# A change to a kernel

A Trainium2 kernel in Tile. Each change is traced through the code before it is run; then its result is given, and at the end why.

## The inputs

From the reference program:

~~~python
D_MODEL = 1024
BATCH = 1
SEQ = 1024
DEPTH = 1
GRID_W = 64
CTX_LEN = 256
GLA_HEADS = 4
GLA_DK = 64
GLA_DV = 128
GLA_WIDTH = GLA_HEADS * GLA_DV
GATE_RANK = 16
GATE_NORMALIZER = 16.0
CHUNK = 64
POOL_WINDOWS = (2, 4, 8, 16)
POOL_GROUP = 128
POOL_WIDTH = POOL_GROUP * len(POOL_WINDOWS)
MIX_WIDTH = GLA_WIDTH + POOL_WIDTH
Q_COLS = GLA_HEADS * GLA_DK
K_COLS = GLA_HEADS * GLA_DK
V_COLS = GLA_WIDTH
G_COLS = GLA_WIDTH
A_COLS = 2 * GATE_RANK
P_COLS = POOL_WIDTH
OFF_K = Q_COLS
OFF_V = OFF_K + K_COLS
OFF_G = OFF_V + V_COLS
OFF_A = OFF_G + G_COLS
OFF_P = OFF_A + A_COLS
IN_COLS = OFF_P + P_COLS
N_GROUPS = 4
EXPERTS_PER_GROUP = 8
N_EXPERTS = N_GROUPS * EXPERTS_PER_GROUP
TOP_K_INNER = 2
D_EXPERT = 256
EPS = 1e-6
kernel_name = "hybrid_gla_pool_hmoe_prefix_dit"
_drawn_inputs = setup_inputs
def setup_inputs(seed: int = 0) -> dict:
    key = jax.random.key(seed)
    ks = jax.random.split(key, 24)
    f32 = jnp.float32
    def nrm(k, shape, s):
        return jax.random.normal(k, shape, f32) * s
    D = D_MODEL
    return {
        "x": nrm(ks[0], (BATCH, SEQ, D), 1.0),
        "c": nrm(ks[1], (BATCH, D), 1.0),
        "ctx": nrm(ks[2], (BATCH, CTX_LEN, D), 1.0),
        "c_ctx": nrm(ks[3], (D,), 1.0),
        "w_ada": nrm(ks[4], (DEPTH, D, 6 * D), D ** -0.5),
        "b_ada": nrm(ks[5], (DEPTH, 6 * D), 0.02),
        "norm1_g": 1.0 + nrm(ks[6], (DEPTH, D), 0.02),
        "w_in": nrm(ks[7], (DEPTH, D, IN_COLS), D ** -0.5),
        "w_decay": nrm(ks[8], (DEPTH, 2, GATE_RANK, GLA_HEADS * GLA_DK), GATE_RANK ** -0.5),
        "b_decay": nrm(ks[9], (DEPTH, 2, GLA_HEADS * GLA_DK), 0.1),
        "gla_norm_g": 1.0 + nrm(ks[10], (DEPTH, GLA_DV), 0.02),
        "w_pool": nrm(ks[11], (DEPTH, len(POOL_WINDOWS), POOL_GROUP, POOL_GROUP), POOL_GROUP ** -0.5),
        "pool_scale": 1.0 + nrm(ks[12], (DEPTH, POOL_WIDTH), 0.02),
        "w_out": nrm(ks[13], (DEPTH, MIX_WIDTH, D), MIX_WIDTH ** -0.5),
        "norm2_g": 1.0 + nrm(ks[14], (DEPTH, D), 0.02),
        "w_router_group": nrm(ks[15], (DEPTH, D, N_GROUPS), D ** -0.5),
        "w_router_expert": nrm(ks[16], (DEPTH, D, N_EXPERTS), D ** -0.5),
        "w_expert_in": nrm(ks[17], (DEPTH, N_EXPERTS, D, 2 * D_EXPERT), D ** -0.5),
        "w_expert_out": nrm(ks[18], (DEPTH, N_EXPERTS, D_EXPERT, D), D_EXPERT ** -0.5),
        "final_norm_g": 1.0 + nrm(ks[19], (D,), 0.02),
    }
def setup_inputs(seed=0):
    import zlib
    import numpy as np
    out = dict(_drawn_inputs(seed))
    spreads = {}
    factors = {}
    for name, (base, spread) in spreads.items():
        noise = np.random.default_rng([zlib.crc32(name.encode()), seed]).standard_normal(out[name].shape)
        drawn = base * np.exp(spread * noise) if base else spread * noise
        out[name] = __import__('jax').numpy.asarray(drawn.astype(out[name].dtype))
    for name, factor in factors.items():
        out[name] = (out[name] * factor).astype(out[name].dtype)
    return out
~~~

## The kernel

This version passes the check below. Parts that the changes do not touch are left out, as marked.

~~~python
from contextlib import ExitStack
import concourse.bass as bass
import concourse.tile as tile
from concourse import mybir
from concourse.bass import ds
from concourse._compat import with_exitstack
F32 = mybir.dt.float32
F32R = mybir.dt.float32r
BF = mybir.dt.bfloat16
I32 = mybir.dt.int32
U32 = mybir.dt.uint32
AF = mybir.ActivationFunctionType
OP = mybir.AluOpType
AX = mybir.AxisListType
PSUM = bass.MemoryType.PSUM
DRAM = bass.MemoryType.DRAM
P = 128
D = 1024
NT = 8
NCT = 2
# ... lines 21 to 31 stand in the diff
NXB = 3
BIG = 1.0e6
O_ID, O_MF, O_MB, O_CF, O_CB, O_DM, O_LE, O_IO = (128 * j for j in range(8))
O_TRI = 1024
O_IND = 1152
O_SEL = 1154
# ... lines 38 to 44 stand in the diff
    import numpy as np
    s = np.arange(P)[:, None]
    t = np.arange(P)[None, :]
    c = np.zeros((P, N_CST), np.float32)
    half = P // 2
    c[:, O_ID:O_ID + P] = s == t
    c[:, O_MF:O_MF + P] = ((s <= t).astype(np.float32) - (s < half)) / 16.0
    c[:, O_MB:O_MB + P] = ((s >= t).astype(np.float32) - (s >= half)) / 16.0
    c[:, O_CF:O_CF + P] = (s > t) / 16.0
    c[:, O_CB:O_CB + P] = (s < t) / 16.0
    c[:, O_DM:O_DM + P] = 1.0 + (s == t)
    c[:, O_LE:O_LE + P] = s <= t
    c[:, O_IO:O_IO + P] = t
    c[:, O_TRI:O_TRI + P] = s < t
    c[:half, O_IND] = 1.0 / 16.0
    c[half:, O_IND + 1] = 1.0 / 16.0
    for j in range(4):
        c[32 * j, O_SEL + j] = 1.0
        c[32 * j, O_S2] = 1.0
        c[32 * j + 1, O_S2 + 1] = 1.0
# ... lines 65 to 70 stand in the diff
        lo = w // 2
        hi = w - 1 - lo
        cnt = []
        for n in (16, 64):
            i = np.arange(n)
            cnt.append(np.clip(i + hi + 1, 0, n) - np.clip(i - lo, 0, n))
        inv[g] = 1.0 / (cnt[0][:, None] * cnt[1][None, :]).astype(np.float32)
    return c, inv.reshape(4, 1024)
def row_bcast(ap_row, n, parts=P):
    return bass.AP(tensor=ap_row.tensor, offset=ap_row.offset, ap=[[0, parts], [1, n]])
@with_exitstack
def hybrid_layer(ctx, tc, x, c, ctx_in, c_ctx, w_ada, b_ada, norm1_g, w_in, w_decay, b_decay, gla_norm_g,
                 w_pool, pool_scale, w_out, norm2_g, w_rg, w_re, w_e_in, w_e_out, final_g, cst_d, inv_d, out,
                 dbg=None):
    nc = tc.nc
    ve, sc, gp, te, sy = nc.vector, nc.scalar, nc.gpsimd, nc.tensor, nc.sync
    def dump(name, ap):
        if dbg is not None and name in dbg:
            sy.dma_start(dbg[name], ap)
    x = x[0]
    ctx_in = ctx_in[0]
    w_ada = w_ada[0]
    b_ada = b_ada[0]
    w_in = w_in[0]
    w_out = w_out[0]
    w_e_in = w_e_in[0]
    w_e_out = w_e_out[0]
    out = out[0]
    const = ctx.enter_context(tc.tile_pool(name="const", bufs=1))
    dram = ctx.enter_context(tc.tile_pool(name="scratch", bufs=1, space=DRAM))
    kvb_d = [dram.tile([P, 1280], F32, name=f"kvb_d{i}") for i in range(NT)]
    g_d = [dram.tile([P, 512], F32, name=f"g_d{i}") for i in range(NT)]
    mod_d = dram.tile([4096], F32, name="mod_d")
    h2_d = dram.tile([D, D], F32, name="h2_d")
    x2_d = dram.tile([D, D], F32, name="x2_d")
    tab_d = dram.tile([P, NX, 4], I32, name="tab_d")
    cst = const.tile([P, N_CST], F32, name="cst")
    ident = cst[:, O_ID:O_ID + P]
    phx = ExitStack()
    xp = phx.enter_context(tc.tile_pool(name="xp", bufs=4, side="right"))
    cc = xp.tile([16, P], F32, name="cc", bufs=1)
    vec = xp.tile([28, P], F32, name="vec", bufs=1)
    cT = const.tile([P, 8, 32], F32, name="cT")
    Acol = const.tile([P, 2, 8], F32, name="Acol")
    Scol = const.tile([P, 2, 8], F32, name="Scol")
    vcol = const.tile([P, 28], F32, name="vcol")
    n1col, pscol, shcol, sccol = vcol[:, 0:8], vcol[:, 8:12], vcol[:, 12:20], vcol[:, 20:28]
    sel2 = const.tile([P, 2], F32, name="sel2")
    mhalf = const.tile([P, 8], F32, name="mhalf")
    tri = const.tile([P, P], BF, name="tri")
    ones = const.tile([P, P], BF, name="ones")
    wr = const.tile([P, 8, 36], F32, name="wr")
    mle = cst[:, O_LE:O_LE + P].bitcast(I32)
    gnb = const.tile([P, P], F32, name="gnb")
    sc.dma_start(cc[0:8], c.rearrange("b (k p) -> (b k) p", p=P))
    sc.dma_start(cc[8:16], c_ctx.rearrange("(k p) -> k p", p=P))
    sy.dma_start(cst[:, 0:P], cst_d[:, 0:P])
    sy.dma_start(sel2, cst_d[:, O_S2:O_S2 + 2])
    sc.dma_start(vec[0:8], norm1_g.rearrange("b (k p) -> (b k) p", p=P))
    sc.dma_start(vec[8:12], pool_scale.rearrange("b (k p) -> (b k) p", p=P))
    sc.dma_start(vec[12:28], b_ada[0:2048].rearrange("(k p) -> k p", p=P))
    gp.memset(mhalf, -0.5)
    gp.memset(cT, 0.0)
    gp.memset(ones, 1.0)
    def rms_rstd(dst, ss, n, width):
        ve.tensor_scalar(dst, ss, 1.0 / width, EPS, op0=OP.mult, op1=OP.add)
        gp.tensor_tensor(dst, dst, mhalf[:, :n], OP.pow)
    def split(hi, lo, src):
        sc.activation(hi, src, AF.Copy)
        ve.tensor_tensor(lo, src, hi.bitcast(F32), OP.subtract)
    def bank(pool, tag, bufs):
        return pool.tile([P, 512], F32, name="ps_" + tag, tag=tag, bufs=bufs)
# ... lines 143 to 172 left out
    def tokproj(dst, hs, w, ks=range(8)):
        (ah, al), (bh, bl) = hs, w
        for k in ks:
            te.matmul(dst, lhsT=ah[:, k], rhs=bh[k], start=(k == 0), stop=False)
            te.matmul(dst, lhsT=ah[:, k], rhs=bl[k], start=False, stop=False)
            te.matmul(dst, lhsT=al[:, k], rhs=bh[k], start=False, stop=(k == 7))
    with tc.tile_pool(name="pp", bufs=2) as pp, tc.tile_pool(name="psP", bufs=1, space=PSUM) as psP:
# ... lines 180 to 183 left out
        def x_tile(i):
            xs = xts[i]
            junk = xp.tile([P, D], BF, name="junk", bufs=1)
# ... lines 187 to 189 left out
            rms_rstd(rstd, ss, 1, float(D))
            ve.tensor_scalar(xs, xs, rstd, None, op0=OP.mult)
            for b in range(2):
                pt = bank(psP, "tr", 2)
                for j in range(4):
                    k = 4 * b + j
                    te.transpose(pt[:, j * P:(j + 1) * P], xs[:, k * P:(k + 1) * P], ident)
                dst = hall[:, 4 * b:4 * b + 4, i * P:(i + 1) * P]
                src = pt.rearrange("p (j t) -> p j t", j=4)
                if b:
                    ve.tensor_copy(dst, src)
                else:
                    sc.activation(dst, src, AF.Copy)
# ... lines 203 to 205 left out
        pc = bank(psP, "ad", 1)
        te.transpose(pc[:, 0:16], cc, ident[:16, :16])
        te.transpose(pc[:, 16:44], vec, ident[:28, :28])
        ve.tensor_copy(cT[:, :, 0:2], pc[:, 0:16].rearrange("p (t k) -> p k t", t=2))
        ve.tensor_copy(vcol, pc[:, 16:44])
        ve.tensor_scalar(sccol, sccol, 1.0, None, op0=OP.add)
# ... lines 212 to 217 left out
        def ada_cols(kp):
            acc = bank(psP, "ad", 1)
# ... lines 220 to 226 left out
            m = bank(psP, "md", 1)
# ... lines 228 to 250 left out
        def pool_out(acc, half):
            for g in range(4):
                dst = mix[:, 4 + g, half * 512:(half + 1) * 512]
                if g % 2:
                    ve.tensor_copy(dst, acc[g])
                else:
                    sc.activation(dst, acc[g], AF.Copy)
        acc = [bank(psP, f"acc{g}", 1) for g in range(4)]
# ... lines 259 to 282 left out
        gpool = phg.enter_context(tc.tile_pool(name="gp", bufs=2, side="right"))
        wg, wg_steps = load_split(gpool, [(1024, 1536)], "wg")
        acc = [bank(psP, f"acc{g}", 1) for g in range(4)]
# ... lines 286 to 291 left out
    sy.dma_start(cst[:, P:], cst_d[:, P:])
    sc.dma_start(gnb, row_bcast(gla_norm_g[0], P))
    ve.tensor_copy(tri, cst[:, O_TRI:O_TRI + P])
    def pool_group(g):
        w = (2, 4, 8, 16)[g]
        lo = w // 2
        src = mix[:, 4 + g, :]
# ... lines 299 to 306 left out
        gp.tensor_copy(cur[:, :, lo:lo + 64], src.rearrange("p (r c) -> p r c", c=64))
        bufs = [b, a]
# ... lines 309 to 335 left out
        gp.tensor_tensor(src, y, src, OP.subtract)
# ... lines 337 to 342 left out
    with tc.tile_pool(name="psG", bufs=1, space=PSUM) as psG:
        arow = [None]
        def ada_row(g, k):
            if k == 0:
                arow[0] = bank(psG, "ad", 2)
# ... lines 348 to 359 left out
        for i in range(NT):
            hs = tile_split(i)
            pg = bank(psG, "mm", 3)
# ... lines 363 to 365 left out
            ve.tensor_tensor(gs.rearrange("p (h d) -> p h d", h=H), gs.rearrange("p (h d) -> p h d", h=H),
                             gnb[:, None, :].to_broadcast([P, H, P]), OP.mult)
# ... lines 368 to 373 left out
    smain = phs.enter_context(tc.tile_pool(name="smain", bufs=1, side="right"))
# ... lines 375 to 391 left out
    X = smain.tile([P, NT + NCT, 3, H], F32, name="X")
# ... lines 393 to 395 left out
    def dir_bcast(ap):
        return ap.rearrange("p (h d) -> p h d", h=H)[:, :, None, :].to_broadcast([P, H, 2, 64])
    def state_step(lo, n, i, prev, last):
        q = slice(lo, lo + 64)
        nxt = St[q, n % 2]
        if not last:
            for h in range(H):
                ve.scalar_tensor_tensor(nxt[:, h], prev[:, h], X[q, i, 2, h:h + 1], dS[q, i, h],
                                        op0=OP.mult, op1=OP.add)
        if i < NT:
            ve.tensor_tensor(dS[q, i], prev, X[q, i, 0, :][:, :, None].to_broadcast([64, H, P]), OP.mult)
        return nxt
    with tc.tile_pool(name="kv", bufs=2) as kv, tc.tile_pool(name="psK", bufs=1, space=PSUM) as psK:
        order = [8, 9] + list(range(NT))
        proj = {}
        st = {}
        def k_proj(n):
            hs = tile_split(order[n])
            pk = bank(psK, "pk", 2)
            tokproj(pk[:, 0:288], hs, wka)
            st[n] = dict(hs=hs, pk=pk)
        def v_proj(n, ks):
            if ks[0] == 0:
                st[n]["pv"] = bank(psK, "pv", 2)
            tokproj(st[n]["pv"], st[n]["hs"], wv, ks)
        def decay_in(n):
# ... lines 422 to 426 left out
            pa = bank(psK, "pa", 1)
            te.transpose(pa[0:33, 0:P], aext, ident)
            aT = s["aT"] = kv.tile([33, P], F32, name="aT")
            ve.tensor_copy(aT, pa[0:33, 0:P])
        def decay(n):
            s = st[n]
            pz = bank(psK, "pz", 1)
# ... lines 434 to 439 left out
            ve.scalar_tensor_tensor(la, pz, 0.0, t1, op0=OP.min, op1=OP.subtract)
        def cumulate(n):
# ... lines 442 to 445 left out
            pb = bank(psK, "pb", 1)
            for d, o in enumerate((O_MF, O_MB) if lat else (O_CF, O_CB)):
                te.matmul(hview(pb)[:, :, d, :], lhsT=cst[:, o:o + P], rhs=hview(la)[:, :, d, :],
                          start=True, stop=True)
            psm = bank(psK, "pa", 1)
            for h in range(H):
                te.matmul(psm[:, 2 * h:2 * h + 2], lhsT=la[:, h * P:(h + 1) * P], rhs=cst[:, O_IND:O_IND + 2],
# ... lines 453 to 457 left out
            sc.activation(X[0:64, i, 0:2, :], pss[0:64], AF.Exp)
            sc.activation(X[64:P, i, 0, :], pss[64:P, 1], AF.Exp)
            sc.activation(X[64:P, i, 1, :], pss[64:P, 0], AF.Exp)
            ve.tensor_tensor(X[:, i, 2, :], X[:, i, 0, :], X[:, i, 1, :], OP.mult)
            if lat:
                ve.tensor_copy(kvb[:, 0:512], pb)
        def state(n):
# ... lines 465 to 467 left out
            pd = bank(psK, "pd", 1)
# ... lines 469 to 472 left out
            if i < NT:
                ve.tensor_tensor(dS[:, i], pdv, X[:, i, 1, :][:, :, None].to_broadcast([P, H, P]), OP.mult)
            else:
                ve.tensor_copy(dS[:, i], pdv)
        def q_proj(i):
            hs = tile_split(i)
            pq = bank(psK, "pk", 2)
# ... lines 480 to 512 left out
        for n, i in enumerate([8] + list(range(NT - 1, -1, -1))):
            prev = state_step(64, n, i, prev, i == 0)
        dump("S", dS)
# ... lines 516 to 526 left out
    def logit_part(pool, i, b, src, tag):
        pt = bank(pool, tag, 3)
        for j in range(4):
            te.transpose(pt[:, j * P:(j + 1) * P], src[:, j * P:(j + 1) * P], ident)
        return pt
    def logit_mm(pool, i, b, xT):
        pl = bank(pool, "lg", 1)[:, 0:36]
# ... lines 534 to 536 left out
    def out_proj(pool, i, w):
        hh = wst.tile([P, 8, P], F32R, name="hh", bufs=2)
        hl = wst.tile([P, 8, P], F32R, name="hl", bufs=2)
        src = mix[:, :, i * P:(i + 1) * P]
        sc.activation(hh, src, AF.Copy)
        (gp if i and w is not wo else ve).tensor_tensor(hl, src, hh.bitcast(F32), OP.subtract)
        return bank(pool, "mm", 2 if w is not wo else 1), (hh, hl)
    with tc.tile_pool(name="qp", bufs=2) as qp, tc.tile_pool(name="psQ", bufs=1, space=PSUM) as psQ:
# ... lines 545 to 547 left out
        def pool_mix(g):
            for half in range(2):
                hs = slice(half * 512, (half + 1) * 512)
                po = bank(psQ, "tr", 3)
                te.matmul(po, lhsT=wpg[:, g], rhs=mix[:, 4 + g, hs], start=True, stop=True)
                sc.activation(mix[:, 4 + g, hs], po, AF.Copy, scale=pscol[:, g:g + 1])
        def router_cols():
            pt = bank(psQ, "tr", 3)
            te.transpose(pt[:, 0:24], rows, ident[:24, :24])
            col = qp.tile([P, 24], F32, name="col", bufs=1)
            ve.tensor_copy(col, pt[:, 0:24])
            ve.scalar_tensor_tensor(col[:, 8:16], col[:, 8:16], 1.0, col[:, 16:24], op0=OP.add, op1=OP.mult)
            wb = qp.tile([P, 8, 36], F32, name="wb", bufs=1)
            ve.tensor_tensor(wb, wr, col[:, 0:8][:, :, None].to_broadcast([P, 8, 36]), OP.mult)
            ve.tensor_tensor(wr, wr, col[:, 8:16][:, :, None].to_broadcast([P, 8, 36]), OP.mult)
            ve.tensor_reduce(wbs, wb.rearrange("p k n -> p n k"), AX.X, OP.add)
        def router_bias():
            pb = bank(psQ, "tr", 3)
# ... lines 566 to 583 left out
        def qk_T(i):
# ... lines 585 to 587 left out
            for dst, src in ((s["q"], s["qb"]), (s["k"], s["kb"])):
                pt = bank(psQ, "tr", 3)
                for h in range(H):
                    te.transpose(pt[:, h * P:(h + 1) * P], src[:, h * P:(h + 1) * P], ident)
                if src is s["qb"]:
                    sc.activation(dst, pt, AF.Copy)
                else:
                    ve.tensor_copy(dst, pt)
        def scores(i):
            s = at[i]
            pf, pbk = bank(psQ, "pf", 1), bank(psQ, "pb", 1)
            for d, dst in ((1, pbk), (0, pf)):
                for h in range(H):
                    te.matmul(dst[:, h * P:(h + 1) * P], lhsT=s["k"][64 * d:64 * d + 64, h * P:(h + 1) * P],
# ... lines 602 to 604 left out
            ve.copy_predicated(am, mle[:, None, :].to_broadcast([P, H, P]), pf.rearrange("p (h t) -> p h t", h=H))
            (ve if i < 2 else gp).tensor_tensor(am, am, cst[:, O_DM:O_DM + P][:, None, :].to_broadcast([P, H, P]), OP.mult)
        def mix_heads(i):
            s = at[i]
            po = bank(psQ, "po", 1)
# ... lines 610 to 616 left out
            ve.tensor_reduce(ss, og, AX.X, OP.add)
            rms_rstd(ss, ss, H, float(P))
            ve.tensor_tensor(og, po.rearrange("p (h t) -> p h t", h=H), ss[:, :, None].to_broadcast([P, H, P]), OP.mult)
            (ve if i < 2 else gp).tensor_tensor(og, og, s["g"].rearrange("p (h t) -> p h t", h=H), OP.mult)
        def mix_out(i):
            pt = bank(psQ, "tr", 3)
            for h in range(H):
                te.transpose(pt[:, h * P:(h + 1) * P], at[i]["o"][:, h], ident)
            sc.activation(mix[:, 0:4, i * P:(i + 1) * P], pt.rearrange("p (h t) -> p h t", h=H), AF.Copy)
        def out0(i):
            ts_ = slice(i * P, (i + 1) * P)
            xr = qp.tile([P, 512], F32, name="xr")
            sy.dma_start(xr, x[ts_, 0:512])
# ... lines 630 to 633 left out
            ve.tensor_tensor(x2, x2, xr, OP.add)
            sy.dma_start(x2_d[ts_, 0:512], x2)
            sc.activation(xr, x2, AF.Square, accum_out=ss0[:, i:i + 1])
        def logit0(i):
            pt = logit_part(psQ, i, 0, at[i]["x2"], "tr")
            xT = qp.tile([P, 4, P], F32, name="xT")
            sc.activation(xT, pt.rearrange("p (j t) -> p j t", j=4), AF.Copy)
# ... lines 641 to 643 left out
        with tc.manual_schedule(engines={mybir.EngineType.PE}):
# ... lines 645 to 650 left out
            for n in range(NT + 6):
# ... lines 652 to 657 left out
                if n == 6:
                    sc.dma_start(shm, row_bcast(mod_d[D:2 * D], D))
                    sc.dma_start(scm, row_bcast(mod_d[2 * D:3 * D], D))
                    for b in range(2):
                        ns = slice(b * 512, (b + 1) * 512)
                        n2b = qp.tile([P, 512], F32, name="xr")
# ... lines 664 to 670 left out
    late = ctx.enter_context(tc.tile_pool(name="late", bufs=1, side="right"))
# ... lines 672 to 674 left out
    idx_x = late.tile([P, NX], I32, name="idx_x")
    wtab_x = late.tile([P, NX], F32, name="wtab_x")
    eid_x = late.tile([P, NX], I32, name="eid_x")
    nxm = late.tile([P, 1], I32, name="nxm")
# ... lines 679 to 681 left out
    one = late
    w1p = ctx.enter_context(tc.tile_pool(name="w1p", bufs=1, side="right"))
    rt = ctx.enter_context(tc.tile_pool(name="rt", bufs=1, side="right"))
    ohall = one.tile([P, NT, 2, E], F32, name="ohall")
    ohb = one.tile([P, NT, E], BF, name="ohb")
    wgt = one.tile([P, NT, 2], F32, name="wgt")
    posall = one.tile([P, NT, 2], F32, name="posall")
    tok = one.tile([P, NT], F32, name="tok")
    rst = one.tile([P, NT], F32, name="rst")
    for i in range(NT):
        gp.tensor_scalar(tok[:, i:i + 1], cst[:, O_TOK:O_TOK + 1], float(i * P), None, op0=OP.add)
    i8 = cst[:, O_I8:O_I8 + 8]
    iota = cst[:, O_IO:O_IO + P]
    ph2 = ExitStack()
    op = ph2.enter_context(tc.tile_pool(name="op", bufs=2))
    psO = ph2.enter_context(tc.tile_pool(name="psO", bufs=1, space=PSUM))
# ... lines 698 to 701 left out
    tsum = bank(psO, "ts", 1)
    def onehot(dst, val, top, m, n):
        t = rt.tile([P, m, 8], F32, name="oh_t", tag="oh_t")[:, :, 0:n]
        for i in range(m):
            ve.scalar_tensor_tensor(t[:, i], val[:, i], top[:, i], i8[:, 0:n], op0=OP.is_ge, op1=OP.mult)
        mn = rt.tile([P, m, 1], F32, name="oh_m", tag="oh_m")
        ve.tensor_reduce(mn[:, :, 0], t, AX.X, OP.min)
        ve.tensor_tensor(dst, i8[:, None, 0:n].to_broadcast([P, m, n]), mn.to_broadcast([P, m, n]), OP.is_equal)
    def route(a, b):
        m = b - a
        rs = slice(a, b)
        def tl(name, *shape):
            return rt.tile([P, m, *shape], F32, name=name, tag=name)
        lg = lga[:, rs]
        gm = tl("gm", 1)
        ve.tensor_reduce(gm[:, :, 0], lg[:, :, 0:4], AX.X, OP.max)
        eg = tl("eg", 4)
        ve.tensor_tensor(eg, lg[:, :, 0:4], gm.to_broadcast([P, m, 4]), OP.subtract)
# ... lines 720 to 723 left out
        ve.tensor_tensor(gsel, lg[:, :, 4:36].rearrange("p i (g e) -> p i g e", g=4),
                         G[:, :, :, None].to_broadcast([P, m, 4, 8]), OP.mult)
        s8 = tl("s8", 8)
        ve.tensor_reduce(s8, gsel.rearrange("p i g e -> p i e g"), AX.X, OP.add)
# ... lines 728 to 730 left out
        yield
        O = tl("O", 2, 8)
        e2 = tl("e2", 1)
        ve.tensor_tensor(e2, top[:, :, 1:2], top[:, :, 0:1], OP.subtract)
# ... lines 735 to 739 left out
        for ch in range(2):
            ve.tensor_tensor(ohall[:, rs, ch].rearrange("p i (g e) -> p i g e", g=4),
                             G[:, :, :, None].to_broadcast([P, m, 4, 8]),
                             O[:, :, ch][:, :, None, :].to_broadcast([P, m, 4, 8]), OP.mult)
        ve.tensor_tensor(ohb[:, rs], ohall[:, rs, 0], ohall[:, rs, 1], OP.add)
        den = tl("den", 1)
        ve.tensor_reduce(den[:, :, 0], eg, AX.X, OP.add)
        ve.scalar_tensor_tensor(den, e2, 1.0, den, op0=OP.add, op1=OP.mult)
        ve.reciprocal(wgt[:, rs, 0:1], den)
        ve.tensor_tensor(wgt[:, rs, 1:2], wgt[:, rs, 0:1], e2, OP.mult)
    def counts(a, b):
        pcum = bank(psO, "cm", 1)[:, 0:(b - a) * E].rearrange("p (i e) -> p i e", e=E)
# ... lines 752 to 756 left out
    def place(a, b, pcum):
        m = b - a
        rs = slice(a, b)
        en = ve if b == NT else gp
        jk = rt.tile([P, m, 2, E], F32, name="jk", tag="jk")
        V = rt.tile([P, m, 2, 2, E], F32, name="V", tag="V")
        en.tensor_tensor(V[:, :, :, 0], ohall[:, rs],
                         tok[:, rs, None, None].to_broadcast([P, m, 2, E]), OP.mult)
        en.tensor_tensor(V[:, :, :, 1], ohall[:, rs], wgt[:, rs, :, None].to_broadcast([P, m, 2, E]), OP.mult)
        ve.tensor_tensor(jk, ohall[:, rs], pcum[:, :, None, :].to_broadcast([P, m, 2, E]), OP.mult)
        ve.tensor_reduce(posall[:, rs], jk, AX.X, OP.add)
        S = rt.tile([P, m, 2, P], F32, name="S", tag="S")
        for i in range(a, b):
            for ch in range(2):
                ve.tensor_scalar(S[:, i - a, ch], iota, posall[:, i, ch:ch + 1], None, op0=OP.is_equal)
        return V, S
    def tables(a, b, V, S):
        for i in range(a, b):
            for ch in range(2):
                te.matmul(tsum[:, 0:2 * E], lhsT=S[:, i - a, ch], rhs=V[:, i - a, ch].rearrange("p a e -> p (a e)"),
                          start=(i == 0 and ch == 0), stop=(i == NT - 1 and ch == 1))
    def finish_idx(ti, tw, ix, wt):
        em = rt.tile([P, E], F32, name="ix_e")[:, 0:ti.shape[1]]
        ve.tensor_scalar(em, ti, 0.5, BIG, op0=OP.is_lt, op1=OP.mult)
# ... lines 781 to 789 left out
    def wslab(src, n):
        t = slabs[ring[0] % len(slabs)]
        ring[0] += 1
        for k in range(2):
            q = slice(4 * k, 4 * k + 4)
            rows, cols = (slice(k * P, (k + 1) * P), slice(0, 512)) if n == 2 else (slice(0, P), slice(k * 512, k * 512 + 512))
            sy.dma_start(t[:, q], src[rows, cols].rearrange("p (q n) -> p q n", n=P))
        return t
    def expert_slab(e, j):
        src = w_e_in if j < 4 else w_e_out
        src = src[e] if isinstance(e, int) else src[ds(e, 1), :, :].rearrange("a k n -> (a k) n")
        if j < 4:
            return wslab(src[j * 256:(j + 1) * 256], 2)
        return wslab(src[(j - 4) * P:(j - 3) * P], 1)
# ... lines 804 to 809 left out
    def out1_in(i):
        ts_ = slice(i * P, (i + 1) * P)
        xr = x1[i] = op.tile([P, 512], F32, name="xr")
        sy.dma_start(xr, x[ts_, 512:1024])
# ... lines 814 to 821 left out
    def out1_rstd(i):
        ss = rst[:, i:i + 1]
        ve.tensor_tensor(ss, ss, ss0[:, i:i + 1], OP.add)
        rms_rstd(ss, ss, 1, float(D))
# ... lines 826 to 835 left out
    def logit1(i):
        pt = logit_part(psO, i, 1, x2b[i % 3][:, 512:], "tr")
        sc.activation(xTb[i % 2], pt.rearrange("p (j t) -> p j t", j=4), AF.Copy)
# ... lines 839 to 841 left out
    with tc.manual_schedule(engines={mybir.EngineType.PE, mybir.EngineType.DVE}):
# ... lines 843 to 850 left out
            tokproj(po1[n], h1[n], wo2, range(3))
            if n:
                logit1(n - 1)
            tokproj(po1[n], h1[n], wo2, range(3, 8))
            if n:
                out1_h2(n - 1)
            if n in (4, 5):
                next(rA, None)
            if n == 6:
                next(rB, None)
            if group:
                tables(*group)
                group = None
            out1_x2(n)
            if n == 6:
                group = (0, 3) + place(0, 3, counts(0, 3))
            if n:
                logit1_mm(n - 1)
            out1_rstd(n)
        i = NT - 1
        next(rB, None)
        logit1(i)
        pcum = counts(3, 5)
        out1_h2(i)
        logit1_mm(i)
        group = (3, 5) + place(3, 5, pcum)
        next(rC)
        next(rC, None)
        tables(*group)
        tables(5, 8, *place(5, 8, counts(5, 8)))
        tfin = rt.tile([P, 2 * E], F32, name="tfin")
        ve.tensor_copy(tfin, tsum[:, 0:2 * E])
        finish_idx(tfin[:, ND:E], tfin[:, E + ND:], idx[:, 0:NS], wtab[:, 0:NS])
        first = [wsplit(expert_slab(ND, j)) for j in range(4)]
    ph2.close()
    ph3 = ExitStack()
    mo = ph3.enter_context(tc.tile_pool(name="mo", bufs=2))
    for j in range(N_W2):
        slabs.append(mo.tile([P, 8, P], F32, name=f"wz{j}", bufs=1))
    psM = ph3.enter_context(tc.tile_pool(name="psM", bufs=1, space=PSUM))
    ecol = cst[:, O_IO:O_IO + E]
    cnt = one.tile([P, E], F32, name="cnt")
    rank = one.tile([E, 1], F32, name="rank")
    M = one.tile([E, E], F32, name="M")
    eid = one.tile([1, E], I32, name="eid")
    def expert_order():
        pt = bank(psM, "py", 3)
        for j in range(NT):
            te.matmul(pt[:, 0:E], lhsT=ones, rhs=ohb[:, j], start=(j == 0), stop=(j == NT - 1))
        ve.tensor_copy(cnt, pt[:, 0:E])
        key = one.tile([E, E], F32, name="key")
        t = one.tile([E, E], F32, name="key_t")
        col = one.tile([E, 1], F32, name="key_c")
        ve.scalar_tensor_tensor(key, cnt[0:E], float(E), ecol[0:E], op0=OP.mult, op1=OP.add)
        ve.tensor_scalar(key[:, ND:], ecol[0:E, ND:], -float(E), None, op0=OP.add)
        ve.tensor_tensor(t, key, ident[0:E, 0:E], OP.mult)
        ve.tensor_reduce(col, t, AX.X, OP.add)
        ve.tensor_scalar(t, key, col, None, op0=OP.is_lt)
        ve.tensor_reduce(rank, t, AX.X, OP.add)
        ve.tensor_scalar(M, cst[0:E, O_RK:O_RK + E], rank, None, op0=OP.is_equal)
    def order_tables():
        pe = bank(psM, "py", 3)
        te.matmul(pe[0:1, 0:E], lhsT=cst[0:E, O_TOK:O_TOK + 1], rhs=M, start=True, stop=True)
        ve.tensor_scalar(eid, pe[0:1, 0:E], -1.0, None, op0=OP.add)
        pt = bank(psM, "px", 1)
        for a in range(2):
            te.transpose(pt[0:E, a * P:(a + 1) * P], tfin[:, a * E:(a + 1) * E], ident)
        tT = rt.tile([E, 2, P], F32, name="tT")
        ve.tensor_copy(tT, pt[0:E, 0:2 * P].rearrange("p (a n) -> p a n", a=2))
        pt = bank(psM, "py", 3)
        for a in range(2):
# ... lines 922 to 1020 stand in the diff
        tab = one.tile([P, NX, 4], I32, name="tab")
        gp.tensor_copy(tab[:, :, 0], idx_x)
        gp.tensor_copy(tab[:, :, 1], eid_x)
        gp.tensor_copy(tab[:, :, 2].bitcast(F32), wtab_x)
        gp.tensor_copy(tab[:, :, 3], eid_x)
        sy.dma_start(tab_d, tab)
    nblk = [0]
    class Block:
        def __init__(self, ev, m, ix, wt, pre=()):
            self.ev, self.m, self.wt = ev, m, wt[0:m]
            self.pre = pre if isinstance(pre, dict) else dict(enumerate(pre))
            self.off = bass.IndirectOffsetOnAxis(ap=ix[0:m].bitcast(U32), axis=0)
        def gather(self):
            self.xg = xbufs[nblk[0] % NXB][0:self.m]
            nblk[0] += 1
            gp.indirect_dma_start(out=self.xg, out_offset=None, in_=h2_d, in_offset=self.off, bounds_check=D - 1,
                                  oob_is_err=False)
        def weights(self, j):
            if j not in self.pre:
                if callable(self.ev):
                    self.ev = self.ev()
                self.pre[j] = wsplit(expert_slab(self.ev, j))
            return self.pre[j]
        def rows(self):
            m = self.m
            xh = self.xh = wst.tile([P, 8, P], F32R, name="hh", bufs=2)[:, :, 0:m]
            xl = self.xl = wst.tile([P, 8, P], F32R, name="hl", bufs=2)[:, :, 0:m]
            nb = 8 if m <= 64 else 4
            for b in range(0, 8, nb):
                pt = bank(psM, "tx", 2)[:, 0:nb * m]
                for j in range(nb):
                    k = b + j
                    te.transpose(pt[:, j * m:(j + 1) * m], self.xg[:, k * P:(k + 1) * P], ident[0:m, 0:m])
                split(xh[:, b:b + nb], xl[:, b:b + nb], pt.rearrange("p (j t) -> p j t", j=nb))
        def w1(self, kk):
            if kk == 0:
                self.ph = bank(psM, "ph", 2)[0:self.m]
            wh, wl = self.weights(kk)
            for j in range(2):
                k = 2 * kk + j
                ns = slice(j * 512, (j + 1) * 512)
                te.matmul(self.ph, lhsT=self.xh[:, k], rhs=wh[:, ns], start=(k == 0), stop=False)
                te.matmul(self.ph, lhsT=self.xh[:, k], rhs=wl[:, ns], start=False, stop=False)
                te.matmul(self.ph, lhsT=self.xl[:, k], rhs=wh[:, ns], start=False, stop=(k == 7))
        def gate(self):
            ga = self.ga = mo.tile([P, 256], F32, name="ga")[0:self.m]
            sc.activation(ga, self.ph[:, 0:256], AF.Silu)
            ve.tensor_tensor(ga, ga, self.ph[:, 256:512], OP.mult)
        def gate_T(self):
            m = self.m
            pt = bank(psM, "tx", 2)[:, 0:2 * m]
            for j in range(2):
                te.transpose(pt[:, j * m:(j + 1) * m], self.ga[:, j * P:(j + 1) * P], ident[0:m, 0:m])
            self.gh = mo.tile([P, 2, P], F32R, name="gh")[:, :, 0:m]
            self.gl = mo.tile([P, 2, P], F32R, name="gl")[:, :, 0:m]
            split(self.gh, self.gl, pt.rearrange("p (j t) -> p j t", j=2))
        def w2(self):
            m = self.m
            py = [bank(psM, "py", 3)[0:m], bank(psM, "py", 3)[0:m]]
            for j in range(2):
                wh, wl = self.weights(4 + j)
                for n in range(2):
                    ns = slice(n * 512, (n + 1) * 512)
                    te.matmul(py[n], lhsT=self.gh[:, j], rhs=wh[:, ns], start=(j == 0), stop=False)
                    te.matmul(py[n], lhsT=self.gh[:, j], rhs=wl[:, ns], start=False, stop=False)
                    te.matmul(py[n], lhsT=self.gl[:, j], rhs=wh[:, ns], start=False, stop=(j == 1))
            y = mo.tile([P, D], F32, name="y")[0:m]
            for n in range(2):
                ns = slice(n * 512, (n + 1) * 512)
                ve.scalar_tensor_tensor(y[:, ns], py[n], self.wt, gtm[0:m, ns], op0=OP.mult, op1=OP.mult)
            gp.indirect_dma_start(out=x2_d, out_offset=self.off, in_=y, in_offset=None, bounds_check=D - 1,
                                  oob_is_err=False, compute_op=OP.add)
    def placed_expert(n):
        return lambda: sy.value_load(eid[0:1, n:n + 1], min_val=0, max_val=E - 1)
    extra = extra_blocks()
    units = []
    for n in range(E):
        m = CAPS[PLACES[n]]
        b = Block(ND + n if n < NS else placed_expert(n), min(m, P), idx[:, n:n + 1], wtab[:, n:n + 1],
                  () if n else first)
        units.append([b])
        if m > P:
            s = PLACES[n] - (E - NDB)
            units[n].append(Block(None, m - P, idx_x[:, s:s + 1], wtab_x[:, s:s + 1], b.pre))
    with tc.manual_schedule(engines={mybir.EngineType.PE}):
        for n in range(2):
            units[n][0].gather()
        expert_order()
        units[0][0].rows()
        units[0][0].w1(0)
        units[0][0].w1(1)
        order_tables()
        for n, u in enumerate(units):
            nxt, ahead = (units[n + k] if n + k < E else [] for k in (1, 2))
            for b in u:
                b.w1(2)
            early = len(u) == len(nxt) == len(ahead) == 1
            if early:
                ahead[0].gather()
            todo = list(nxt)
            if len(u) == 1 and todo:
                todo.pop(0).rows()
            for b in u:
                b.w1(3)
                if todo:
                    todo.pop(0).rows()
            if not early:
                for b in ahead:
                    b.gather()
            for b in u:
                b.gate()
            for b in nxt:
                b.w1(0)
            for b in u:
                b.gate_T()
            for b in nxt:
# ... lines 1137 to 1143 stand in the diff
        row = mo.tile([P, 4], I32, name="row")
        sy.dma_start(row, tab_d[:, ds(n, 1), :].rearrange("p a f -> p (a f)"))
        ev = sy.value_load(row[0:1, 1:2], min_val=0, max_val=E - 1)
        b = Block(ev, P, row[:, 0:1], row[:, 2:3].bitcast(F32))
        b.gather()
        b.rows()
        for kk in range(4):
            b.w1(kk)
        b.gate()
        b.gate_T()
        b.w2()
    ph3.close()
    rp.close()
    ph1.close()
    mixp.close()
    with tc.tile_pool(name="tail", bufs=2) as tl:
        fgb = tl.tile([P, D], F32, name="fgb", bufs=1)
        y1 = [tl.tile([P, D], F32, name="y1", bufs=NT) for i in range(NT)]
        for i in range(NT):
            (sy if i % 2 else sc).dma_start(y1[i], x2_d[i * P:(i + 1) * P])
            if i == 1:
                sc.dma_start(fgb, row_bcast(final_g, D))
        for i in range(NT):
            jk = tl.tile([P, D], BF, name="jk3")
            ss = tl.tile([P, 1], F32, name="ss3")
            sc.activation(jk, y1[i], AF.Square, accum_out=ss)
            rms_rstd(ss, ss, 1, float(D))
            ve.scalar_tensor_tensor(y1[i], y1[i], ss, fgb, op0=OP.mult, op1=OP.mult)
            sy.dma_start(out[i * P:(i + 1) * P], y1[i])
_INS = ["x", "c", "ctx", "c_ctx", "w_ada", "b_ada", "norm1_g", "w_in", "w_decay", "b_decay", "gla_norm_g", "w_pool",
        "pool_scale", "w_out", "norm2_g", "w_router_group", "w_router_expert", "w_expert_in", "w_expert_out",
        "final_norm_g"]
_OUTS = [((1, 1024, 1024), "float32")]
def kernel(**inputs):
    import numpy as _np
    import concourse.bacc as _bacc
    import concourse.tile as _tile
    from concourse import mybir as _mybir
    from concourse.bass_utils import run_bass_kernel_spmd as _run
    nc = _bacc.Bacc("TRN2", target_bir_lowering=False, num_devices=1)
    arrays, args = {}, []
    named = [(name, _np.ascontiguousarray(inputs[name])) for name in _INS]
    named += list(zip(("const_a", "const_b"), constants()))
    for name, a in named:
        arrays[f"in_{name}_dram"] = a
        args.append(nc.dram_tensor(f"in_{name}_dram", a.shape, _mybir.dt.from_np(a.dtype), kind="ExternalInput").ap())
    for i, (shape, dtype) in enumerate(_OUTS):
        dt = _mybir.dt.from_np(_np.dtype(dtype))
        args.append(nc.dram_tensor(f"out_{i}_dram", shape, dt, kind="ExternalOutput").ap())
    with _tile.TileContext(nc) as tc:
        hybrid_layer(tc, *args)
    r = _run(nc, [arrays], core_ids=[0])
    return r.results[0]["out_0_dram"]
~~~

## The check

Each version is built for the chip and then run in the instruction-level simulator with its race detector on. The run must end, and the outputs must be finite and agree with the reference within bounds. A version can fail by a data race, a semaphore race, a deadlock, NaN or inf, wrong values, a read of memory that it has not written, or a refusal by the build. The simulator fills memory that was never written with NaN and refuses most reads of bytes that still belong to an earlier tile. Tile gives a tile its slot at its first write; tiles of one tag take their slots in the order in which the code first writes them, while other ready work may be reordered; a deadlock over slots is found when the kernel is built.

## Change 1, to the kernel above

~~~diff
--- before.py
+++ after.py
@@ -21,11 +21,12 @@
 H = 4
 E = 32
 EPS = 1e-6
-NX = 32
+NX = 28
 NS = 5
 ND = E - NS
 CAPS = [128] * NS + [32] * 3 + [48] * 7 + [64] * 4 + [80] * 2 + [96] * 4 + [128] * 5 + [256] * 2
 NDB = 2
+EST = 1
 PLACES = list(range(NS)) + list(range(NS + 8, E)) + list(range(NS, NS + 8))
 N_W1 = 2
 N_W2 = 3
@@ -38,7 +39,8 @@
 O_I8 = 1158
 O_TOK = 1166
 O_RK = 1167
-O_X = O_RK + E
+O_CP = O_RK + E
+O_X = O_CP + E
 O_S2 = O_X + NX
 N_CST = O_S2 + 2
 def constants():
@@ -65,6 +67,7 @@
     c[:, O_I8:O_I8 + 8] = np.arange(8)[None, :] - 1000.0
     c[:, O_TOK] = np.arange(P) + 1.0
     c[:, O_RK:O_RK + E] = PLACES
+    c[:, O_CP:O_CP + E] = [CAPS[r] for r in PLACES]
     c[:, O_X:O_X + NX] = np.arange(NX)[None, :]
     inv = np.zeros((4, 16, 64), np.float32)
     for g, w in enumerate((2, 4, 8, 16)):
@@ -922,99 +925,91 @@
             te.matmul(pt[:, a * E:(a + 1) * E], lhsT=tT[:, a], rhs=M, start=True, stop=True)
         ve.tensor_copy(tfin, pt[:, 0:2 * E])
         finish_idx(tfin[:, NS:E], tfin[:, E + NS:], idx[:, NS:], wtab[:, NS:])
-    def steps(en, dst, src, tmp, pairs):
-        for n, (bound, size) in enumerate(pairs):
-            d = tmp if n else dst
-            en.tensor_scalar(d, src, float(bound), float(size), op0=OP.is_gt, op1=OP.mult)
-            if n:
-                en.tensor_tensor(dst, dst, tmp, OP.add)
-    def capacity(en, dst, rk, tmp):
-        rises = [(-1.0, CAPS[NS])] + [(r - 0.5, CAPS[r] - CAPS[r - 1]) for r in range(NS + 1, E) if CAPS[r] != CAPS[r - 1]]
-        steps(en, dst, rk, tmp, rises + [(-1.0, CAPS[0] - CAPS[NS]), (NS - 0.5, CAPS[NS] - CAPS[0])])
+    def excess(dst, src):
+        ve.tensor_scalar(dst, src, 0.0, None, op0=OP.is_gt)
+        for j in range(1, 8):
+            ve.scalar_tensor_tensor(dst, src, float(P * j), dst, op0=OP.is_gt, op1=OP.add)
     def extra_blocks():
+        ones_e = one.tile([E, P], F32, name="ones_e")
+        gp.memset(ones_e, 1.0)
+        zer = one.tile([P, E], F32, name="zer")
+        gp.memset(zer, 0.0)
+        dg = one.tile([E, 3, E], F32, name="dg")
+        cap = one.tile([E, 1], F32, name="cap")
+        ve.tensor_tensor(dg[:, 0], M, cst[0:E, O_CP:O_CP + E], OP.mult)
+        ve.tensor_reduce(cap, dg[:, 0], AX.X, OP.add)
+        ve.tensor_scalar(dg[:, 0], ident[0:E, 0:E], cap, None, op0=OP.mult)
+        ve.tensor_scalar(dg[:, 1], ident[0:E, 0:E], rank, None, op0=OP.mult)
         pt = bank(psM, "px", 1)
-        dg = one.tile([E, E], F32, name="key")
-        onf = one.tile([E, P], F32, name="onf")
-        gp.memset(onf, 1.0)
-        gp.tensor_scalar(dg, ident[0:E, 0:E], rank, None, op0=OP.mult)
-        te.matmul(pt[:, 0:E], lhsT=onf, rhs=dg, start=True, stop=True)
-        rk = one.tile([P, E], F32, name="rk")
-        ve.tensor_copy(rk, pt[:, 0:E])
+        te.matmul(pt[:, 0:2 * E], lhsT=ones_e, rhs=dg[:, 0:2].rearrange("p a e -> p (a e)"), start=True, stop=True)
         yield
+        er = one.tile([P, 3, E], F32, name="er")
+        ve.tensor_copy(er[:, 0:2], pt[:, 0:2 * E].rearrange("p (a e) -> p a e", a=2))
         over = one.tile([P, E], F32, name="over")
-        tmp = one.tile([P, E], F32, name="xtmp")
-        capacity(gp, over, rk, tmp)
-        gp.tensor_tensor(over, cnt, over, OP.subtract)
+        nx = one.tile([P, E], F32, name="nx")
+        incl = over
+        ve.tensor_tensor(over, cnt, er[:, 0], OP.subtract)
+        excess(nx, over)
+        ve.tensor_tensor_scan(incl, nx, zer, 0.0, op0=OP.add, op1=OP.add)
+        ve.tensor_tensor(er[:, 2], incl, nx, OP.subtract)
+        ve.tensor_scalar(incl, incl, float(NDB), None, op0=OP.add)
+        ve.tensor_copy(nxm, incl[:, E - 1:E])
         yield
-        nx = one.tile([P, E], F32, name="nx")
-        steps(gp, nx, over, tmp, [(P * j, 1.0) for j in range(8)])
-        zer = tmp
-        gp.memset(zer, 0.0)
-        incl = one.tile([P, E], F32, name="incl")
-        ve.tensor_tensor_scan(incl, nx, zer, 0.0, op0=OP.add, op1=OP.add)
-        yield
-        offs = nx
-        gp.tensor_tensor(offs, incl, nx, OP.subtract)
-        gp.tensor_scalar(incl, incl, float(NDB), None, op0=OP.add)
-        gp.tensor_copy(nxm, incl[:, E - 1:E])
-        cmp_ = rt.tile([P, 3, 2, P], F32, name="S", tag="S").rearrange("p a b n -> p (a b n)").bitcast(BF)
-        cmp_ = cmp_[:, 0:NX * E].rearrange("p (x e) -> p x e", e=E)
-        ve.tensor_tensor(cmp_, incl[:, None, :].to_broadcast([P, NX, E]),
-                         cst[:, O_X:O_X + NX][:, :, None].to_broadcast([P, NX, E]), OP.is_le)
-        eidf = one.tile([P, NX], F32, name="eidf")
-        ve.tensor_reduce(eidf, cmp_, AX.X, OP.add)
-        gp.tensor_scalar(eid_x, eidf, float(E - 1), None, op0=OP.min)
-        yield
+        ve.tensor_tensor(dg[:, 0], incl[0:E], ident[0:E, 0:E], OP.mult)
+        ve.tensor_reduce(cap, dg[:, 0], AX.X, OP.add)
+        ve.tensor_scalar(dg[:, 0, 0:NX], cst[0:E, O_X:O_X + NX], cap, None, op0=OP.is_ge)
+        pt = bank(psM, "px", 1)
+        te.matmul(pt[:, 0:NX], lhsT=ones_e, rhs=dg[:, 0, 0:NX], start=True, stop=True)
         obt = rt.tile([P, 3, 2, P], F32, name="S", tag="S").rearrange("p a b n -> p (a b n)")
         obt = obt[:, 0:NT * 2 * E].rearrange("p (n e) -> p n e", e=E)
         oh = ohall.rearrange("p i c e -> p (i c) e")
-        xo = one.tile([P, NT * 2], F32, name="xo")
-        xr = one.tile([P, NT * 2], F32, name="xr")
-        for dst, src in ((xo, offs), (xr, rk)):
-            gp.tensor_tensor(obt, oh, src[:, None, :].to_broadcast([P, NT * 2, E]), OP.mult)
-            ve.tensor_reduce(dst, obt, AX.X, OP.add)
+        pr = one.tile([P, 3, NT * 2], F32, name="pr")
+        for n in range(3):
+            gp.tensor_tensor(obt, oh, er[:, n][:, None, :].to_broadcast([P, NT * 2, E]), OP.mult)
             yield
+            if n == 0:
+                ve.tensor_scalar(eid_x, pt[:, 0:NX], float(E - 1), None, op0=OP.min)
+            ve.tensor_reduce(pr[:, n], obt, AX.X, OP.add)
+        pcap, prk, poff = (pr[:, n] for n in range(3))
         pf_ = posall.rearrange("p i c -> p (i c)")
-        q = one.tile([P, NT * 2], F32, name="q")
-        tm = one.tile([P, NT * 2], F32, name="tm")
-        fl = one.tile([P, NT * 2], F32, name="fl")
-        slot = one.tile([P, NT * 2], F32, name="slot")
-        sec = one.tile([P, NT * 2], F32, name="sec")
-        xb = one.tile([P, NT * 2], F32, name="xb")
-        capacity(gp, q, xr, tm)
-        gp.tensor_tensor(q, pf_, q, OP.subtract)
+        q, tm, fl, slot, sec = (one.tile([P, NT * 2], F32, name=f"xq{j}") for j in range(5))
+        xb = q
+        ve.tensor_tensor(q, pf_, pcap, OP.subtract)
+        ve.tensor_scalar(tm, q, 1.0, None, op0=OP.add)
+        excess(fl, tm)
+        ve.tensor_scalar(tm, fl, 0.5, None, op0=OP.is_lt)
+        ve.scalar_tensor_tensor(sec, pf_, P - 0.5, tm, op0=OP.is_gt, op1=OP.mult)
+        ve.tensor_scalar(tm, fl, 0.5, None, op0=OP.is_gt)
         yield
-        steps(gp, fl, q, tm, [(P * j - 0.5, 1.0) for j in range(8)])
-        yield
-        gp.tensor_scalar(sec, pf_, P - 0.5, None, op0=OP.is_gt)
-        gp.tensor_scalar(tm, fl, 0.5, None, op0=OP.is_lt)
-        gp.tensor_tensor(sec, sec, tm, OP.mult)
-        gp.tensor_scalar(tm, tm, -1.0, 1.0, op0=OP.mult, op1=OP.add)
-        gp.tensor_tensor(xo, xo, fl, OP.add)
-        gp.tensor_scalar(xo, xo, float(NDB - 1 + 100), None, op0=OP.add)
-        gp.tensor_tensor(xo, xo, tm, OP.mult)
-        gp.tensor_scalar(fl, fl, float(-P), float(P), op0=OP.mult, op1=OP.add)
-        gp.tensor_tensor(q, q, fl, OP.add)
-        gp.tensor_tensor(q, q, tm, OP.mult)
-        gp.tensor_scalar(slot, pf_, float(-P), None, op0=OP.add)
-        gp.tensor_tensor(slot, slot, sec, OP.mult)
-        gp.tensor_tensor(slot, slot, q, OP.add)
-        gp.tensor_scalar(xr, xr, float(100 - (E - NDB)), None, op0=OP.add)
-        gp.tensor_tensor(xr, xr, sec, OP.mult)
-        gp.tensor_tensor(xb, xo, xr, OP.add)
-        gp.tensor_scalar(xb, xb, -100.0, None, op0=OP.add)
+        ve.tensor_tensor(poff, poff, fl, OP.add)
+        ve.scalar_tensor_tensor(poff, poff, float(NDB - 1 + 100), tm, op0=OP.add, op1=OP.mult)
+        ve.tensor_scalar(fl, fl, float(-P), float(P), op0=OP.mult, op1=OP.add)
+        ve.tensor_tensor(q, q, fl, OP.add)
+        ve.tensor_tensor(q, q, tm, OP.mult)
+        ve.scalar_tensor_tensor(slot, pf_, float(-P), sec, op0=OP.add, op1=OP.mult)
+        ve.tensor_tensor(slot, slot, q, OP.add)
+        ve.scalar_tensor_tensor(prk, prk, float(100 - (E - NDB)), sec, op0=OP.add, op1=OP.mult)
+        ve.scalar_tensor_tensor(xb, poff, -100.0, prk, op0=OP.add, op1=OP.add)
         px = bank(psM, "px", 1)
-        for n in range(NT * 2):
+        for i in range(0, NT, 2):
+            ox = rt.tile([P, 4, NX], F32, name="ox")
+            ve.tensor_tensor(ox, cst[:, None, O_X:O_X + NX].to_broadcast([P, 4, NX]),
+                             xb[:, 2 * i:2 * i + 4, None].to_broadcast([P, 4, NX]), OP.is_equal)
+            V = rt.tile([P, 4, 2, NX], F32, name="Vx")
+            gp.tensor_tensor(V[:, :, 1], ox, wgt[:, i:i + 2].rearrange("p i c -> p (i c)")[:, :, None]
+                             .to_broadcast([P, 4, NX]), OP.mult)
+            for j in range(2):
+                gp.tensor_scalar(V[:, 2 * j:2 * j + 2, 0], ox[:, 2 * j:2 * j + 2], tok[:, i + j:i + j + 1], None,
+                                 op0=OP.mult)
             yield
-            i, ch = divmod(n, 2)
-            S = rt.tile([P, P], F32, name="Sx", bufs=2)
-            gp.tensor_scalar(S, iota, slot[:, n:n + 1], None, op0=OP.is_equal)
-            V = rt.tile([P, 2, NX], F32, name="Vx", bufs=2)
-            xi = cst[:, O_X:O_X + NX]
-            gp.tensor_scalar(V[:, 0], xi, xb[:, n:n + 1], tok[:, i:i + 1], op0=OP.is_equal, op1=OP.mult)
-            gp.tensor_scalar(V[:, 1], xi, xb[:, n:n + 1], wgt[:, i, ch:ch + 1], op0=OP.is_equal, op1=OP.mult)
-            te.matmul(px[:, 0:2 * NX], lhsT=S, rhs=V.rearrange("p a e -> p (a e)"), start=(n == 0), stop=(n == 15))
-        yield
+            for j in range(4):
+                n = 2 * i + j
+                S = rt.tile([P, P], F32, name="Sx", bufs=2)
+                gp.tensor_scalar(S, iota, slot[:, n:n + 1], None, op0=OP.is_equal)
+                te.matmul(px[:, 0:2 * NX], lhsT=S, rhs=V[:, j].rearrange("p a e -> p (a e)"), start=(n == 0),
+                          stop=(n == NT * 2 - 1))
+                if j % 2:
+                    yield
         tfx = rt.tile([P, 2 * NX], F32, name="tfx")
         ve.tensor_copy(tfx, px[:, 0:2 * NX])
         finish_idx(tfx[:, 0:NX], tfx[:, NX:], idx_x, wtab_x)
@@ -1137,7 +1132,7 @@
                 b.w1(1)
             for b in u:
                 b.w2()
-            for _ in range(2 if n >= 2 else 0):
+            for _ in range(EST if n >= 2 else 0):
                 next(extra, None)
     nxv = nc.values_load(nxm[0:1, 0:1], min_val=NDB, max_val=NX)
     with tc.For_i(NDB, nxv) as n:
~~~

### Trace

1. The diff, in order.
 - Constants: `NX` 32 to 28; `EST = 1`; `O_CP` of 32 columns before `O_X`, filled with `CAPS[r]` for r in `PLACES`.
 - `steps` and `capacity` go; `excess` comes, on VectorE.
 - `extra_blocks` is rewritten: tiles `ones_e`, `zer`, `dg`, `cap`, `er`, `over`, `nx`, `pr`, `xq0..4`; tag "S" once instead of twice; tags "ox", "Vx" in `rt` (bufs 1); "Sx" bufs 2; three "px" banks.
 - The unit loop advances the generator `EST` times per unit from n = 2.

2. Constant columns. `O_RK` = 1167, `O_CP` = 1199, `O_X` = 1231, `O_S2` = 1259, `N_CST` = 1261. `sel2` loads `cst_d[:, O_S2:O_S2 + 2]`, still by name. `cst[:, P:]` loads the rest. `CAPS` has 5+3+7+4+2+4+5+2 = 32 entries; `PLACES` has 5 + 24 + 3... `range(NS + 8, E)` is 13..31, 19 entries, plus `range(5, 13)`, 8: total 32. The assignment broadcasts 32 values over 128 rows.

3. Is the generator exhausted before `tab` is needed? Yields by hand: one after the first matmul (1), one after `nxm` (2), three in the n loop (3 to 5), one after `tm` is_gt (6), then four trips of 1 + 2 yields, 12 more (18). `for i in range(0, NT, 2)` gives i = 0, 2, 4, 6. The end is reached by call 19. Units n = 2..31 give 30 calls, one each. So call 19 falls at n = 20 and the write of `tab_d` follows. `nxm` is written by call 2. Units finish with all traced.

4. Are the `units` loop's reads of `idx_x` and `wtab_x` by the second Blocks of the 256 places in time? `CAPS[PLACES[n]]` = 256 for ranks 30 and 31; `PLACES` index of 30 is 5 + (30-13) = 22, of 31 is 23. Their gather is called at n + 2 = 22, i.e. in iteration n = 20, before the `next` at the end of that iteration. At n = 20, u = units[20], nxt = units[21], ahead = units[22] of length 2, so `early` is false and `for b in ahead: b.gather()` runs in iteration 20, reading `idx_x[:, 0:1]`. Calls made by then: at the ends of n = 2..19, 18 calls. Call 18 stops at the eighteenth yield, the one after j = 3 of i = 6. `finish_idx(tfx...)` lies past that yield and runs on call 19, at the end of n = 20.

5. Check the yield count, since everything hangs on it. Before the px loop: `yield` after the ones_e matmul; `yield` after `nxm`; in `for n in range(3)` a `yield` each; `yield` after the `fl` comparison. Six. In the loop: one before the j loop; `if j % 2: yield` for j = 1 and 3. Three times four is twelve. Total 18. Is anything called earlier? `extra = extra_blocks()` runs no body, and no other `next(extra` shows in printed lines. The lines around `order_tables` and the unit loop are printed; only the loop's shown hunk calls it. In the old code, the yields were 1+1+1+1+2+1+1+16+1 = 25, two per unit, so calls 1 to 36 by n = 19 covered them.

6. Does gather at n = 20 truly concern `idx_x` unwritten? `units[n].append(Block(None, m - P, idx_x[:, s:s + 1], ...))` with s = `PLACES[n] - (E - NDB)` = 30 - 30 = 0. m - P = 128. Place n = 22: `PLACES[22]`: indices 0..4 give 0..4; index 5 gives 13; index 22 gives 30. Yes. `CAPS` check: ranks 0-4 128; 5-7 32; 8-14 48; 15-18 64; 19-20 80; 21-24 96; 25-29 128; 30-31 256. Matches. Iteration 20 has `units[n + k]` for k = 2 equal to units[22]. So the gather that reads `idx_x[:, 0:1]` is traced before `finish_idx(tfx[:, 0:NX], tfx[:, NX:], idx_x, wtab_x)`. Is `idx_x` written elsewhere? It is allocated in `late` and the lines 672 to 674 and 679 to 681 are left out, but in the printed lines `finish_idx` in the generator is its writer.

7. Does Tile reorder this into safety? Dependencies come from traced access history, so a read traced before the first write has no producer. A tile also takes its slot at its first write; here a read comes first. The check refuses such a read of unwritten memory, a gather's read of its index tile. A NaN-filled offset would be that same fault.8. The remaining places, briefly.
 - PSUM: "px" has one buffer. The second `pt` bank is read by `eid_x` in the n = 0 trip, before `px` is first written, and the first by `er` before that. `order_tables` reads its own into `tT`. These close.
 - `incl = over`: the scan reads `nx` and `zer` and writes `over`, whose old values `excess` has already consumed.
 - `dg[:, 0, 0:NX]`: `is_ge` of x against `cap`, which by then holds incl; summing over experts counts incl <= x, as the old `is_le` did.
 - `excess` on `q + 1`: integers, q+1 > 128j equals q > 128j - 0.5 - 0.5 in the integer sense, the old bound.
 - GpSimd operands in the new code are all SBUF; PSUM reads (`er`, `eid_x`) are on VectorE, as the Trainium skill's PSUM page requires by giving GpSimd no PSUM access.
 - NX = 28: `nxv` has `max_val=NX`; whether any routing needs more than 28 blocks is not deciding here.

9. Weighing. The arithmetic and the PSUM reuse hold. The schedule does not: 18 yields at one step per unit put the write of `idx_x` and `wtab_x` at the end of iteration 20, while the second block of unit 22 gathers through `idx_x[:, 0:1]` inside iteration 20. That read precedes the write on every schedule, since Tile makes the later-traced write of `idx_x` wait for the earlier-traced read. The forecast is a read of memory never written; finite wrong rows from a junk index would be only a second form of it.

Verdict before the run: it reads memory that it has not written, or goes out of bounds (chance of passing: 4 in 100).

### Result

The version read memory that it had not written, or went out of bounds.

~~~text
RuntimeError: Attempt to read data for sbuf tensor idx_x_3653 (id: 437) accessed memory that's potentially conflicting with
  - dS_1401 (line 396, id: 220)
~~~

## Trying a fix

Step 4 found this: unit 22's gather reads `idx_x` in iteration 20, before call 19 reaches `finish_idx`. The message's `idx_x_3653` (id 437) is that unwritten tile, its bytes still counted as those of `dS_1401` (id 220, line 396). One earlier call is needed.

~~~diff
--- before.py
+++ after.py
@@ -1133,5 +1133,5 @@
             for b in u:
                 b.w2()
-            for _ in range(EST if n >= 2 else 0):
+            for _ in range(EST if n >= 1 else 0):
                 next(extra, None)
     nxv = nc.values_load(nxm[0:1, 0:1], min_val=NDB, max_val=NX)
~~~

Starting at n = 1 makes call 19 fall at the end of n = 19, so `finish_idx` writes `idx_x` and `wtab_x` before iteration 20 gathers unit 22. `M`, `rank` and `cnt` already exist by n = 1, and no tile is added. The margin is one iteration's boundary, which suffices for a traced dependency. The rewritten arithmetic and the limit of 28 blocks, never compared with the reference so far, remain the risk. Chance of passing: 85 in 100.

The patched version passed the check.

The patched version passes, so the earlier call lets the second block of place 22 gather through written indices; it was not run on a chip. This cures the fault and keeps `EST = 1`. It gives up only the generator's later start. "One earlier call is needed" is too narrow: skipping the yield after j = 3 of i = 6 would, by the code, also move `finish_idx` to n = 19.

## Why change 1 failed

The rule comes from the code: a gather traced before its index tile is written has no producer. Before the change, the same `PLACES` was protected by the generator's pace: 25 yields at two calls per unit put the last write on call 26, at n = 14. On a chip, by the code, the gather would index `h2_d` by stale bytes, while the later scatter uses the right index: wrong sums wherever that block holds tokens (not run).

The trace in hindsight. Steps 4 to 6 decided it, and the recount agrees. Step 4's "Their gather is called at n + 2 = 22, i.e. in iteration n = 20" holds for place 22 only: place 23 gathers in iteration 21, already after call 19 before the patch. Step 2's "5 + 24 + 3..." is false, and the same step puts it right: 5 + 19 + 8 = 32. The result settles step 7's open alternative: the bytes were refused as `dS` data, not met as a NaN offset. Step 6 stated that some allocation lines are left out, and relied on `finish_idx` as the writer of `idx_x`, though the lines of its body that would write `ix` (among 781 to 789) are left out; the message and the passing patch bear this out. No second fault showed: the patched version keeps `NX = 28` and the rewritten arithmetic, and its outputs agree with the reference on the check's inputs.

To carry over. When a change alters a generator's yields, its calls per loop trip or the trip of its first call, count the yields up to the write that a reader needs, and see that this write is traced before the first read, prefetch distance and the order inside the trip included.
